# A change to a kernel

A Trainium2 kernel in raw Bass. Each change is traced through the code before it is run; then its result is given, and at the end why.

## The inputs

From the reference program:

~~~python
D_MODEL = 2048
BATCH = 1
SEQ = 256
DEPTH = 1
DEC_BATCH = 8
DEC_SEQ = 1
PAST_LEN = 256
PAGE_SIZE = 128
HEAD_DIM = 128
HEADS_PER_GROUP = 4
GROUPS = ((128, 1), (512, 4), (2048, 16))
N_GROUPS = len(GROUPS)
SUB_WIN = 128
ATT_W = HEADS_PER_GROUP * HEAD_DIM
ATT_SCALE = HEAD_DIM ** -0.5
D_CONV = D_MODEL // 2
CONV_W = 3
D_FF = 5632
ROPE_THETA = 10000.0
EPS = 1e-6
IN_SIZES = (D_CONV,) * 3 + (ATT_W,) * (3 * N_GROUPS) + (D_MODEL,) * 2
D_IN_PROJ = sum(IN_SIZES)
IN_SPLITS = tuple(int(s) for s in np.cumsum(IN_SIZES)[:-1])
kernel_name = 'hybrid_shortconv_dilated_swa_decoder_step'
_drawn_inputs = setup_inputs
def setup_inputs(seed: int = 0) -> dict:
    key = jax.random.key(seed)
    ks = jax.random.split(key, 20)
    f32 = jnp.float32
    def nrm(k, shape, scale):
        return jax.random.normal(k, shape, f32) * scale
    w_eff = [min(win, PAST_LEN) for win, _ in GROUPS]
    kv_shape = lambda w: (DEPTH, DEC_BATCH, w, 2, HEADS_PER_GROUP, HEAD_DIM)
    return {
        'x_prompt': nrm(ks[0], (BATCH, SEQ, D_MODEL), 1.0),
        'x_sample': nrm(ks[1], (DEC_BATCH, DEC_SEQ, D_MODEL), 1.0),
        'cache_kv_g1': nrm(ks[2], kv_shape(w_eff[0]), 1.0),
        'cache_kv_g2': nrm(ks[3], kv_shape(w_eff[1]), 1.0),
        'cache_kv_g3': nrm(ks[4], kv_shape(w_eff[2]), 1.0),
        'state_conv_mix': nrm(ks[5], (DEPTH, DEC_BATCH, CONV_W - 1, D_CONV), 1.0),
        'state_conv_ffn': nrm(ks[6], (DEPTH, DEC_BATCH, CONV_W - 1, D_FF), 1.0),
        'norm_mix': 1.0 + nrm(ks[7], (DEPTH, D_MODEL), 0.02),
        'w_in': nrm(ks[8], (DEPTH, D_MODEL, D_IN_PROJ), D_MODEL ** -0.5),
        'conv_mix_w': nrm(ks[9], (DEPTH, CONV_W, D_CONV), CONV_W ** -0.5),
        'w_conv_out': nrm(ks[10], (DEPTH, D_CONV, D_MODEL), D_CONV ** -0.5),
        'w_attn_out': nrm(ks[11], (DEPTH, ATT_W, D_MODEL), ATT_W ** -0.5),
        'w_out': nrm(ks[12], (DEPTH, D_MODEL, D_MODEL), D_MODEL ** -0.5),
        'norm_ffn': 1.0 + nrm(ks[13], (DEPTH, D_MODEL), 0.02),
        'w_ffn_in': nrm(ks[14], (DEPTH, D_MODEL, 2 * D_FF), D_MODEL ** -0.5),
        'ffn_conv_w': nrm(ks[15], (DEPTH, CONV_W, D_FF), CONV_W ** -0.5),
        'ffn_conv_b': nrm(ks[16], (DEPTH, D_FF), 0.01),
        'w_ffn_down': nrm(ks[17], (DEPTH, D_FF, D_MODEL), D_FF ** -0.5),
        'norm_final': 1.0 + nrm(ks[18], (D_MODEL,), 0.02),
    }
def setup_inputs(seed=0):
    import zlib
    import numpy as np
    out = dict(_drawn_inputs(seed))
    spreads = {}
    factors = {'norm_ffn': 2.869, 'ffn_conv_b': 8.0, 'norm_final': 2.818}
    for name, (base, spread) in spreads.items():
        noise = np.random.default_rng([zlib.crc32(name.encode()), seed]).standard_normal(out[name].shape)
        drawn = base * np.exp(spread * noise) if base else spread * noise
        out[name] = __import__('jax').numpy.asarray(drawn.astype(out[name].dtype))
    for name, factor in factors.items():
        out[name] = (out[name] * factor).astype(out[name].dtype)
    return out
~~~

## The kernel

This version passes the check below. Parts that the changes do not touch are left out, as marked.

~~~python
from contextlib import ExitStack
import numpy as np
import concourse.bass as bass
from concourse import mybir
F32 = mybir.dt.float32
F32R = mybir.dt.float32r
ALU = mybir.AluOpType
ACT = mybir.ActivationFunctionType
AX_X = mybir.AxisListType.X
P = 128
D_MODEL = 2048
D_CONV = 1024
D_FF = 5632
HEADS = 4
HEAD_DIM = 128
GROUPS = ((128, 1), (512, 4), (2048, 16))
NG = len(GROUPS)
# ... lines 18 to 20 left out
SEQ = 256
BATCH = 8
PAST = 256
T = SEQ + BATCH
# ... lines 25 to 28 left out
KT = D_MODEL // P
CT = D_CONV // P
FT = D_FF // P
GW = 512
RING = 4
AHEAD = 3
TILES = GW // P
# ... lines 36 to 42 left out
GROUP0, QUAD0 = {}, {}
# ... lines 44 to 46 left out
    GROUP0[_name], QUAD0[_name] = _g, _c // RING
# ... lines 48 to 53 left out
for _n, (_name, _j) in enumerate(WOVEN):
    MIX_AT[_name, _j] = (GROUP0["mix"] + _n, QUAD0["mix"] + _c // RING, _c % RING)
    _c += N_MODEL if _name == "gate_b" else N_ATT
assert QUAD0["mix"] + _c // RING == QUAD0["w_out"]
# ... lines 58 to 62 left out
STRIP = P // HEADS
TURNS = 2 * (P // STRIP) ** 2
SCORE, EXP, NORM, TURN, OUT = 5, 6, 7, 9, 11
OUT_PIECES = ((0, 1), (1, 3), (3, 6), (6, 10), (10, 14), (14, 16))
TOKENS = ((0, 0), (P, 0), (T - P, 2 * P - (T - P)))
# ... lines 68 to 76 stand in the diff
UNIT_KEYS = 2 * P + (NG - 1) * P
MASK_N = 2 * UNIT_KEYS
ST = 2 + 2 * BATCH
def trunk_program(nc, x_fm, w_in, w_conv_out, w_attn_out, w_out, w_ffn_in, w_ffn_down, params, rope_tab,
                  masks, ident_in, st_mix_in, st_ffn_in, caches, q_new, kv_new,
                  y_out, p_kv, s_kv, conv_state_out, ffn_state_out):
    with ExitStack() as ctx:
        def sem(name):
            return ctx.enter_context(nc.semaphore(name))
        base = -(-nc.sbuf_base // 64) * 64
        size = {F32: 4, F32R: 4}
        cursor = [base]
        def place(name, shape, dt=F32, at=None):
            off = cursor[0] if at is None else at
            n = size[dt] * int(np.prod(shape[1:]))
            t = nc.alloc_sbuf_tensor_at(name, list(shape), dt, offset=off)
            if at is None:
                cursor[0] = off + -(-n // 32) * 32
            return t
# ... lines 96 to 100 left out
        raw = place("raw", [P, RING, 2, GW])
# ... lines 102 to 104 left out
        h_hi, h_lo = place_rows("h_rows", KT)
# ... lines 106 to 110 left out
        part = place("part", [P, 2, T])
        par = place("par", [P, PAR_N])
        ident = place("ident", [P, P])
        ones = place("ones", [P, P])
        st_at = cursor[0]
# ... lines 116 to 121 left out
        sc_a = place("sc_a", [ROWS_A, BATCH * HEADS])
        sc_b = place("sc_b", [ROWS_B, BATCH * HEADS])
        small = place("small", [P, 4, 2 * HEADS])
        ssmall = place("ssmall", [BATCH * HEADS, 4])
        att_tmp = place("att_tmp", [P, HEADS * BATCH])
# ... lines 127 to 133 stand in the diff
        x = place("x", [P, KT, T], at=ab_at)
        att_hi = place("att_hi", [P, HEADS, T], F32R)
        att_lo = place("att_lo", [P, HEADS, T], F32R)
        zone = cursor[0]
        qkv = place("qkv", [P, 3 * NG * HEADS, T])
        sq0 = place("sq0", [P, KT, T], at=zone + 4 * 12 * T)
        vtok = place("vtok", [P, 2, NG * HEADS * HEAD_DIM])
        mask = place("mask", [P, MASK_N])
        tmp_at = cursor[0]
        qraw = place("qraw", [P, HEADS, T])
        qswap = place("qswap", [P, HEADS, T])
        prob = place("prob", [P, UNIT_KEYS], at=tmp_at)
        prob_t = place("prob_t", [P, UNIT_KEYS], at=tmp_at + 4 * UNIT_KEYS)
# ... lines 147 to 150 left out
        tap_tmp = place("tap_tmp", [P, FT, BATCH], at=cursor[0])
# ... lines 152 to 154 left out
        cursor[0] = zone
# ... lines 156 to 168 left out
        cursor[0] = mix_at
# ... lines 170 to 173 left out
        end_d = cursor[0]
        cursor[0] = zone
# ... lines 176 to 180 left out
        yg = place("yg", [P, KT, T], at=h_at)
        end_e = cursor[0]
        assert max(end_b, end_c, end_d, end_e) <= nc.sbuf_usable_end, (end_b, end_c, end_d, end_e, nc.sbuf_usable_end)
        acc = ctx.enter_context(nc.psum_tensor("acc", [P, TILES, 512], F32))
        side = ctx.enter_context(nc.psum_tensor("side", [P, 4 * 512], F32))
        SCORES, TURNED, HEAD_OUT = 0, 2 * 512, 3 * 512 + 256
        STATS = 3 * 512
        holds = sem("holds")
        raw_landed = [sem(f"raw_landed{i}") for i in range(RING)]
# ... lines 190 to 196 stand in the diff
        x_landed = [sem(f"x_landed{i}") for i in range(KT // 2)]
        par_landed, rot_landed, mask_landed, ident_landed, st_landed = (
            sem("par_landed"), sem("rot_landed"), sem("mask_landed"), sem("ident_landed"), sem("st_landed"))
        last_squared = sem("last_squared")
        h_hi_ready, h_lo_ready, squared, part_ready = sem("h_hi_ready"), sem("h_lo_ready"), sem("squared"), sem("part_ready")
        two_added, part_cleared = sem("two_added"), sem("part_cleared")
        r_spread, joined = sem("r_spread"), sem("joined")
        sumsq_ready, ms_ready, r2_ready, r_ready = sem("sumsq_ready"), sem("ms_ready"), sem("r2_ready"), sem("r_ready")
        ones_ready, zpad_ready = sem("ones_ready"), sem("zpad_ready")
        eps_ready, root_ready = sem("eps_ready"), sem("root_ready")
        rot_r_ready, swapped, rope_parts, roped = sem("rot_r_ready"), sem("swapped"), sem("rope_parts"), sem("roped")
        vtok_ready = sem("vtok_ready")
        scores_done, masked, negmax_ready, exp_ready, rsum_ready, prob_ready = (
            sem("scores_done"), sem("masked"), sem("negmax_ready"), sem("exp_ready"), sem("rsum_ready"), sem("prob_ready"))
        turned, prob_t_ready, head_done, att_f_ready, att_hi_ready, att_ready = (
            sem("turned"), sem("prob_t_ready"), sem("head_done"), sem("att_f_ready"), sem("att_hi_ready"), sem("att_ready"))
        tap2, tap1, conv_y, conv_yr, ab_hi_ready, ab_ready, z_kept = (
            sem("tap2"), sem("tap1"), sem("conv_y"), sem("conv_yr"), sem("ab_hi_ready"), sem("ab_ready"), sem("z_kept"))
        base_step, base_ready = sem("base_step"), sem("base_ready")
        gathered, srow_done, srow_ready, rows_sent, own_out = (
            sem("gathered"), sem("srow_done"), sem("srow_ready"), sem("rows_sent"), sem("own_out"))
        v_landed, kq_landed, prod_ready, scored = sem("v_landed"), sem("kq_landed"), sem("prod_ready"), sem("scored")
        sturned, snegated, smax_ready, sexp_ready, srsum_ready, sprob_ready, spt_done, spt_ready, shead_done = (
            sem("sturned"), sem("snegated"), sem("smax_ready"), sem("sexp_ready"), sem("srsum_ready"),
            sem("sprob_ready"), sem("spt_done"), sem("spt_ready"), sem("shead_done"))
        pt_zeroed, srows_ready, sturned_back = (
            sem("pt_zeroed"), sem("srows_ready"), sem("sturned_back"))
        satt_f, satt_hi, satt_ready = sem("satt_f"), sem("satt_hi"), sem("satt_ready")
        gate_a_ready, gate_b_ready = sem("gate_a_ready"), sem("gate_b_ready")
        mixed, t_hi_ready, t_ready, x_back = sem("mixed"), sem("t_hi_ready"), sem("t_ready"), sem("x_back")
        fz_kept, ftap2, ftap1, fconv, fsilu, fscaled, f_hi_ready, f_ready = (
            sem("fz_kept"), sem("ftap2"), sem("ftap1"), sem("fconv"), sem("fsilu"), sem("fscaled"),
            sem("f_hi_ready"), sem("f_ready"))
        yg_ready, y_ready = sem("yg_ready"), sem("y_ready")
        kv_stored, cache_copied, state_stored, y_stored = sem("kv_stored"), sem("cache_copied"), sem("state_stored"), sem("y_stored")
        def wait_tile(eng, group, quad, n, m):
            if m < TILES - 1:
                eng.wait_ge(tile_done, (TILES - 1) * group + m + 1)
            else:
                eng.wait_ge(slots_free, 4 * quad + RING + n)
        def wait_taken(eng, group, m):
            eng.wait_ge(psum_free, TILES * group + TILES + m + 1)
        def held(eng):
            eng.sem_inc(holds, 1)
        def tiles(t, first, n=1):
            return t[:, bass.ds(first, n), :]
        def over_tiles(row, n=TILES):
# ... lines 244 to 255 stand in the diff
                    held(sp)
                src = weights[k0 * P:(k0 + 2) * P, bass.ds(col, GW)].rearrange("(k p) n -> p k n", p=P)
                sp.dma_start(raw[:, s % RING], src).then_inc(raw_landed[s % RING], 16)
            def group(weights, n, col, quad, s0=0, k0=0):
# ... lines 260 to 276 stand in the diff
                col = (0, 2 * D_CONV, D_CONV)[i % 3] + GW * (i // 3)
                group(w_in, N_MODEL, col, QUAD0["ucb"] + 2 * i)
            gate_col = 3 * D_CONV + 9 * ATT_W
            with sp.Fori(0, 4) as i:
                group(w_in, N_MODEL, GW * i + gate_col, 2 * i + QUAD0["gate_a"])
            with sp.Fori(0, 4) as i:
                group(w_conv_out, N_CONV, GW * i, i + QUAD0["conv_out"])
            for name, j in WOVEN:
                _, quad, s0 = MIX_AT[name, j]
                if name == "gate_b":
                    group(w_in, N_MODEL, GW * j + (gate_col + D_MODEL), quad, s0=s0)
                else:
                    group(w_attn_out, N_ATT, GW * j, quad, s0=s0)
            with sp.Fori(0, 4) as i:
                group(w_out, N_MODEL, GW * i, 2 * i + QUAD0["w_out"])
            for half, pairs, n, first in (("a", PAIRS_A, N_DOWN_A, 0), ("b", PAIRS_B, N_DOWN_B, PAIRS_A)):
# ... lines 293 to 295 left out
                with sp.Fori(0, 2) as i:
                    quad = (2 * n // RING) * i + QUAD0["down_" + half]
                    group(w_ffn_down, n, 2 * GW * i, quad, k0=TILES * first)
                    group(w_ffn_down, n, 2 * GW * i + GW, quad, s0=n, k0=TILES * first)
            for n, (q0, q1) in enumerate(OUT_PIECES):
                sp.wait_ge(y_ready, n + 1)
                sp.dma_start(y_out[:, q0:q1, :], yg[:, q0:q1, :]).then_inc(y_stored, 16)
            sp.wait_ge(y_stored, 16 * len(OUT_PIECES))
            sp.wait_ge(kv_stored, 16 * NG)
            sp.wait_ge(own_out, 16 * NG)
            sp.wait_ge(cache_copied, 16 * NG * BATCH)
            sp.wait_ge(state_stored, 32)
        @block.scalar
        def _(act):
            def hi(quad, s):
                act.wait_ge(raw_landed[s % RING], 16 * quad + 16 * (s // RING + 1))
                act.wait_ge(slots_free, 4 * quad + s + 1)
                act.activation(w_hi[:, s % RING], raw[:, s % RING], ACT.Copy).then_inc(hi_ready, 1)
# ... lines 314 to 354 stand in the diff
            square_rows(1)
            act.wait_ge(par_landed, 16)
            def rope_inputs(group, unit, wait):
                for m in range(TILES):
                    wait_tile(act, group, 2 * group, N_MODEL, m)
# ... lines 360 to 362 left out
                wait_taken(act, group, TILES - 1)
                for dst, src in ((0, 64), (64, 0)):
                    act.activation(qswap[dst:dst + 64, :, :], qraw[src:src + 64, :, :], ACT.Copy).then_inc(swapped, 1)
# ... lines 366 to 386 left out
            def probs_out(u):
                act.wait_ge(turned, u + 1)
                act.activation(prob_t[:, :], side[:, TURNED:TURNED + UNIT_KEYS], ACT.Copy).then_inc(prob_t_ready, 1)
            for slot in range(6 * N_MODEL):
                hi(QUAD0["ucb"], slot + AHEAD)
                if slot == NG + 1:
                    act.wait_ge(srow_done, 1)
                    act.activation(srow[:, :, :].rearrange("p a d -> p (a d)"),
                                   side[0:NG * HEADS * BATCH, 1024:1024 + 3 * HEAD_DIM], ACT.Copy).then_inc(srow_ready, 1)
                for j in range(2):
                    if slot == 24 * j + 17:
                        for m in range(TILES):
                            wait_taken(act, GROUP0["ucb"] + 3 * j + 1, m)
                            act.activation(yb[:, m, :], zb[:, m, 2:2 + T], ACT.Copy,
                                           scale=par_col(PAR_CW + 2 * CT + 4 * j + m)).then_inc(tap2, 1)
                    if slot == 24 * j + 23:
                        wait_taken(act, GROUP0["ucb"] + 3 * j + 2, TILES - 1)
# ... lines 404 to 409 left out
            def gate(name, i, out, ready, early=0):
                his(2 * i + QUAD0[name], 0, N_MODEL + early)
                wait_taken(act, i + GROUP0[name], TILES - 1)
                held(act)
                act.activation(tiles(out, 4 * i, 4), tiles(out, 4 * i, 4), ACT.Sigmoid).then_inc(ready, 1)
# ... lines 415 to 449 left out
            attn_out_group(2, 1)
            his(MIX_AT["attn_out", 3][1], MIX_AT["attn_out", 3][2], MIX_AT["attn_out", 3][2] + 1)
            mix_hi(2)
            attn_out_group(3, 1)
# ... lines 454 to 460 stand in the diff
            def ffn_pair(half, pair0, i, peeled):
                quad, g = 4 * i + QUAD0["ffn_" + half], 2 * i + GROUP0["ffn_" + half]
                p = i + pair0
                his(quad, 0, 7)
# ... lines 465 to 467 left out
                for m in range(TILES):
                    wait_taken(act, g, m)
                    held(act)
                    act.activation(fy[:, m, :], fz[:, m, 2:2 + T], ACT.Identity, bias=par_col(4 * p + (PAR_FB + m)),
                                   scale=par_col(4 * p + (PAR_FW + 2 * FT + m))).then_inc(ftap2, 1)
# ... lines 473 to 478 left out
                act.activation(tiles(f_hi, 4 * i, 4), ff[:, :, :], ACT.Copy).then_inc(f_hi_ready, 1)
# ... lines 480 to 488 left out
            def scale_rows(first, n):
                for q in range(first, first + n):
                    act.activation(yg[:, q, :], x[:, q, :], ACT.Copy, scale=par_col(PAR_GF + q)).then_inc(yg_ready, 1)
            for j in range(4):
# ... lines 493 to 495 left out
                act.wait_ge(part_ready, 8 + j)
                for m in range(TILES):
                    wait_taken(act, GROUP0["down_b"] + j, m)
# ... lines 499 to 504 left out
            act.wait_ge(sumsq_ready, 3)
            act.activation(r_tok[:, :], side[:, 0:3 * 512:512], ACT.Sqrt, bias=eps[:, 0:1], scale=1.0 / D_MODEL).then_inc(root_ready, 1)
            scale_rows(KT - 1, 1)
        @block.vector
        def _(dve):
            def lo(quad, s):
                dve.wait_ge(hi_ready, 4 * quad + s + 1)
                dve.tensor_tensor(w_lo[:, s % RING], raw[:, s % RING], w_hi[:, s % RING].bitcast(F32),
                                  ALU.subtract).then_inc(lo_ready, 1)
            def los(quad, s0, s1):
                for s in range(s0 + AHEAD, s1 + AHEAD):
                    lo(quad, s)
            def take_tiles(take, quad=None, s=None):
                for m in range(TILES):
# ... lines 519 to 528 stand in the diff
                dve.wait_ge(squared, q + (4 * norm + 1))
                if norm or q:
                    dve.wait_ge(part_ready, q + 4 * norm)
# ... lines 532 to 537 stand in the diff
            def row_factor(norm):
                dve.wait_ge(sumsq_ready, norm + 1)
                dve.tensor_scalar(r2[:, :], side[:, STATS:STATS + T], 1.0 / D_MODEL, EPS, ALU.mult,
                                  ALU.add).then_inc(ms_ready, 1)
# ... lines 542 to 562 stand in the diff
                dve.tensor_tensor(out, qraw[:, :, :], over_tiles(rot_r[:, 0, :]), ALU.mult).then_inc(rope_parts, 1)
                dve.tensor_tensor(qswap[:, :, :], qswap[:, :, :], over_tiles(rot_r[:, 1, :]), ALU.mult).then_inc(rope_parts, 1)
                dve.wait_ge(rope_parts, 2 * unit + 2)
                dve.tensor_tensor(out, out, qswap[:, :, :], ALU.add).then_inc(roped, 1)
            def qkv_body(g, peeled, turn=None):
                quad = 6 * g
                if peeled:
# ... lines 570 to 575 stand in the diff
                    dve.wait_ge(r_ready, 1)
                    dve.wait_ge(rot_landed, 16)
                    dve.tensor_tensor(rot_r[:, :, :], rot[:, :, :], over_tiles(r[:, :], 2), ALU.mult).then_inc(rot_r_ready, 1)
                    dve.wait_ge(rot_r_ready, 1)
                else:
# ... lines 581 to 595 left out
            def turn_values(g, first, last):
                for n in range(first, last):
                    half, d, to = n // 16, n // 4 % 4, n % 4
# ... lines 599 to 608 left out
            dve.wait_ge(par_landed, 16)
            for slot in range(6 * N_MODEL):
# ... lines 611 to 616 left out
                group, j = GROUP0["ucb"] + slot // N_MODEL, slot // 24
                if slot == 24 * j + 7:
                    def take_u(m):
                        wait_tile(dve, group, 2 * group, N_MODEL, m)
                        dve.tensor_tensor(ub[:, m, :], acc[:, m, 0:T], r2[:, :], ALU.mult).then_inc(psum_free, 1)
                    take_tiles(take_u, QUAD0["ucb"], slot)
                if slot == 24 * j + 15:
# ... lines 624 to 626 left out
                    wait_taken(dve, group - 1, TILES - 1)
                    def take_c(m):
                        wait_tile(dve, group, 2 * group, N_MODEL, m)
                        dve.tensor_tensor(zb[:, m, 2:2 + T], acc[:, m, 0:T], ub[:, m, :], ALU.mult).then_inc(psum_free, 1)
                    take_tiles(take_c, QUAD0["ucb"], slot)
                for u in range(2 * HEADS):
                    h, odd = u // 2, u % 2
                    if slot == 5 * u + SCORE:
# ... lines 635 to 637 left out
                        dve.scalar_tensor_tensor(prob[:, :], side[:, SCORES:SCORES + UNIT_KEYS], -SCALE,
                                                 mask[:, UNIT_KEYS * odd:UNIT_KEYS * (odd + 1)],
                                                 ALU.mult, ALU.add).then_inc(masked, 1)
# ... lines 641 to 648 left out
                    if slot == 5 * u + OUT:
                        cols = slice(odd, SEQ, 2)
                        dve.wait_ge(head_done, u + 1)
                        dve.tensor_copy(att_f[:, :], side[:, HEAD_OUT:HEAD_OUT + P]).then_inc(att_f_ready, 1)
# ... lines 653 to 657 left out
                if slot == 24 * j + 18:
                    for m in range(TILES):
                        dve.wait_ge(tap2, 4 * j + m + 1)
                        dve.scalar_tensor_tensor(yb[:, m, 0:SEQ], zb[:, m, 1:1 + SEQ], par_col(PAR_CW + CT + 4 * j + m),
                                                 yb[:, m, 0:SEQ], ALU.mult, ALU.add).then_inc(tap1, 1)
                if slot == 24 * j + 19:
                    for m in range(TILES):
                        dve.wait_ge(tap1, 4 * j + m + 1)
                        dve.scalar_tensor_tensor(yb[:, m, 0:SEQ], zb[:, m, 0:SEQ], par_col(PAR_CW + 4 * j + m),
                                                 yb[:, m, 0:SEQ], ALU.mult, ALU.add).then_inc(conv_y, 1)
                    dve.wait_ge(base_ready, 1)
                    dve.tensor_tensor(yb[:, :, SEQ:T], yb[:, :, SEQ:T], base_mix[:, 4 * j:4 * j + 4, :],
                                      ALU.add).then_inc(conv_y, 1)
# ... lines 671 to 682 left out
            def take_gate(name, i, out):
                def take(m):
                    wait_tile(dve, i + GROUP0[name], 2 * i + QUAD0[name], N_MODEL, m)
# ... lines 686 to 690 left out
            with fetched_loop(mybir.EngineType.DVE, 0, 4) as i:
# ... lines 692 to 697 left out
                for n, (out, prod) in enumerate(((sc_a, k_a), (sc_b, k_b))):
                    los(quad, 5 + n, 6 + n)
                    dve.wait_ge(prod_ready, 2 * i + 1 + n)
                    dve.tensor_reduce(out[:, bass.ds(2 * HEADS * i, 2 * HEADS)],
                                      prod[:, :, :].rearrange("p b (h d) -> p (b h) d", h=HEADS),
                                      AX_X, ALU.add).then_inc(scored, 1)
                take_gate("gate_a", i, gate_a)
            def conv_group(i, begun=0):
                quad = QUAD0["conv_out"]
                los(quad, N_CONV * i + begun, N_CONV * (i + 1) - 1)
                def take_a(m):
                    wait_tile(dve, i + GROUP0["conv_out"], quad, N_CONV * (i + 1), m)
# ... lines 710 to 715 left out
            dve.tensor_scalar(sprob[:, :], side[0:BATCH * HEADS, 0:SAMPLE_KEYS], -SCALE, None, ALU.mult).then_inc(snegated, 1)
# ... lines 717 to 735 left out
            def attn_out_group(j):
# ... lines 737 to 746 left out
                dve.tensor_tensor(tf[:, j % 2], tf[:, j % 2], gate_a[:, 4 * j:4 * j + 4, :], ALU.add).then_inc(mixed, 1)
# ... lines 748 to 750 left out
            dve.tensor_copy(srows[:, :], side[:, 1024:1024 + HEAD_DIM]).then_inc(srows_ready, 1)
# ... lines 752 to 769 left out
            take_gate_b(3)
            attn_out_group(2)
            attn_out_group(3)
            def add_to_x(tile, group, quad, n, last=False):
# ... lines 774 to 780 stand in the diff
                                      ALU.add).then_inc(psum_free, 1)
                take_tiles(take, quad, None if last else n - 1)
            dve.wait_ge(x_back, 16)
            clear_sum(1)
# ... lines 785 to 792 stand in the diff
                los(quad, 0, 6)
                if peeled:
                    row_factor(1)
                los(quad, 6, N_MODEL - 1)
# ... lines 797 to 805 left out
                for m in range(TILES):
                    dve.wait_ge(ftap2, 4 * p + m + 1)
                    dve.scalar_tensor_tensor(fy[:, m, 0:SEQ], fz[:, m, 1:1 + SEQ], par_col(4 * p + (PAR_FW + FT + m)),
                                             fy[:, m, 0:SEQ], ALU.mult, ALU.add).then_inc(ftap1, 1)
                los(quad, N_MODEL + 2, N_MODEL + 3)
                for m in range(TILES):
                    dve.wait_ge(ftap1, 4 * p + m + 1)
                    dve.scalar_tensor_tensor(fy[:, m, 0:SEQ], fz[:, m, 0:SEQ], par_col(4 * p + (PAR_FW + m)),
                                             fy[:, m, 0:SEQ], ALU.mult, ALU.add).then_inc(fconv, 1)
                dve.tensor_tensor(fy[:, :, SEQ:T], fy[:, :, SEQ:T], tiles(base_ffn, 4 * p, 4), ALU.add).then_inc(fconv, 1)
# ... lines 816 to 833 left out
            with fetched_loop(mybir.EngineType.DVE, 0, 2) as i:
                quad = (2 * N_DOWN_A // RING) * i + QUAD0["down_a"]
                for half in range(2):
                    los(quad, N_DOWN_A * half, N_DOWN_A * (half + 1) - 1)
                    add_to_x(8 * i + 4 * half, 2 * i + (half + GROUP0["down_a"]), quad, N_DOWN_A * (half + 1))
            with fetched_loop(mybir.EngineType.DVE, 0, PAIRS_B) as i:
                ffn_pair("b", PAIRS_A, i, False)
            clear_sum(2)
            for j in range(4):
                quad = QUAD0["down_b"] + (2 * N_DOWN_B // RING) * (j // 2)
# ... lines 844 to 851 stand in the diff
            dve.wait_ge(root_ready, 1)
            dve.reciprocal(r_tok[:, :], r_tok[:, :]).then_inc(r_ready, 1)
            dve.wait_ge(r_spread, 1)
            for q0, q1 in OUT_PIECES:
                dve.wait_ge(yg_ready, q1)
                dve.tensor_tensor(yg[:, q0:q1, :], yg[:, q0:q1, :], over_tiles(side[:, STATS:STATS + T], q1 - q0),
                                  ALU.mult).then_inc(y_ready, 1)
        @block.tensor
        def _(pe):
# ... lines 861 to 864 left out
            def chunk(quad, s, group, first, last, m_hi, m_lo, kt):
                pe.wait_ge(lo_ready, 4 * quad + s + 1)
                slot = s % RING
                if not first and not last:
                    for k in range(2):
                        high, low = backwards(m_hi[:, kt + k, :]), backwards(m_lo[:, kt + k, :])
                        for w, row in ((w_hi, high), (w_lo, high), (w_hi, low)):
                            for m in range(TILES):
                                mm = pe.matmul(backwards(acc[:, m, 0:T]), w[:, slot, k, m * P:(m + 1) * P], row,
                                               start=False, stop=False)
                    mm.then_inc(slots_free, 1)
                    return
                for m in range(TILES):
                    if first:
                        pe.wait_ge(psum_free, TILES * group + m + 1)
                    cols = slice(m * P, (m + 1) * P)
                    out = backwards(acc[:, m, 0:T])
                    for k in range(2):
                        pe.matmul(out, w_hi[:, slot, k, cols], backwards(m_hi[:, kt + k, :]), start=first and k == 0, stop=False)
                        pe.matmul(out, w_hi[:, slot, k, cols], backwards(m_lo[:, kt + k, :]), start=False, stop=False)
                        mm = pe.matmul(out, w_lo[:, slot, k, cols], backwards(m_hi[:, kt + k, :]), start=False, stop=last and k == 1)
                    if last and m < TILES - 1:
                        mm.then_inc(tile_done, 1)
                mm.then_inc(slots_free, 1)
            def early_chunk(s):
                for k, hi_done, lo_done in ((0, half_hi, half_lo), (1, hi_ready, lo_ready)):
# ... lines 891 to 893 left out
                    pe.wait_ge(h_hi_ready, tile + 1)
# ... lines 895 to 902 left out
                    for m in range(TILES):
                        mm = pe.matmul(backwards(acc[:, m, 0:T]), w_lo[:, s, k, m * P:(m + 1) * P], high, start=False, stop=False)
                mm.then_inc(slots_free, 1)
            def run(quad, group, n, m_hi, m_lo, s0=0, ready=None, counts=None):
                for s in range(n):
                    if ready is not None:
# ... lines 909 to 918 stand in the diff
                    if stats is not None and s == stats_at:
                        row_sums(stats)
                    chunk(quad, s0 + s, group, s == 0, s == N_MODEL - 1, h_hi, h_lo, 2 * s)
            pe.wait_ge(ones_ready, 1)
            for _ in range(WARM_UP):
                pe.matmul(side[:, 0:P], ones[:, :], ones[:, :], start=True, stop=True)
            for s in range(EARLY):
                early_chunk(s)
            h_run(0, 0, start=EARLY)
# ... lines 928 to 932 left out
            def scores(u):
                h, odd = u // 2, slice(u % 2, SEQ, 2)
                if u == 0:
                    pe.wait_ge(psum_free, TILES * GROUP0["ucb"] + TILES)
# ... lines 937 to 939 left out
                for g in range(NG):
                    keys, first, n = (slice(0, SEQ), 0, SEQ) if g == 0 else (odd, P * (g + 1), P)
                    mm = pe.matmul(side[:, SCORES + first:SCORES + first + n],
                                   qkv[:, 12 * g + h, odd], qkv[:, 12 * g + 4 + h, keys], start=True, stop=True)
                mm.then_inc(scores_done, 1)
            def turn_probs(u):
# ... lines 946 to 950 left out
                for b in range(UNIT_KEYS // P):
                    mm = pe.transpose(side[:, TURNED + P * b:TURNED + P * (b + 1)], prob[:, P * b:P * (b + 1)], ident[:, :])
                mm.then_inc(turned, 1)
            def head_out(u):
# ... lines 955 to 959 left out
                for b, (g, kb) in enumerate(blocks):
                    mm = pe.matmul(side[:, HEAD_OUT:HEAD_OUT + P],
                                   vtok[:, kb, (g * HEADS + h) * HEAD_DIM:(g * HEADS + h + 1) * HEAD_DIM],
                                   prob_t[:, P * b:P * (b + 1)], start=b == 0, stop=b == len(blocks) - 1)
                mm.then_inc(head_done, 1)
            pe.wait_ge(ident_landed, 16)
            for slot in range(6 * N_MODEL):
                if slot == NG + 1:
                    pe.wait_ge(gathered, 3)
                    for a in range(3):
                        mm = pe.transpose(side[0:NG * HEADS * BATCH, 1024 + HEAD_DIM * a:1024 + HEAD_DIM * (a + 1)],
                                          sgath[:, a, :], ident[:, :])
                    mm.then_inc(srow_done, 1)
# ... lines 973 to 989 left out
            pe.transpose(side[0:nbh, 0:ROWS_A], sc_a[:, :], ident[0:ROWS_A, 0:ROWS_A]).then_inc(sturned, 1)
            pe.transpose(side[0:nbh, ROWS_A:SAMPLE_KEYS], sc_b[:, :], ident[0:ROWS_B, 0:ROWS_B]).then_inc(sturned, 1)
            conv_group(1)
            pe.wait_ge(sprob_ready, 1)
            pe.transpose(side[0:ROWS_A, 512:512 + nbh], sprob[:, 0:ROWS_A], ident[0:nbh, 0:nbh]).then_inc(spt_done, 1)
            pe.transpose(side[0:ROWS_B, 544:544 + nbh], sprob[:, ROWS_A:SAMPLE_KEYS], ident[0:nbh, 0:nbh]).then_inc(spt_done, 1)
# ... lines 996 to 999 left out
            for b in range(BATCH):
                for n, (pt, v) in enumerate(((pt_a, v_a), (pt_b, v_b))):
                    for h in range(HEADS):
                        mm = pe.matmul(side[STRIP * h:STRIP * (h + 1), 1024:1024 + HEAD_DIM],
                                       pt[:, h, STRIP * b:STRIP * (b + 1)], v[:, b, HEAD_DIM * h:HEAD_DIM * (h + 1)],
                                       start=b + n == 0, stop=b + n == BATCH)
            mm.then_inc(shead_done, 1)
# ... lines 1007 to 1045 left out
            def token_sums(squares, first=False, last=False):
                for c, (t0, _) in enumerate(TOKENS):
                    mm = pe.matmul(side[:, 512 * c:512 * c + P], squares[:, t0:t0 + P], ones[:, :], start=first, stop=last)
# ... lines 1049 to 1051 left out
            for m in range(1, TILES):
                pe.wait_ge(last_squared, m + 1)
                mm = token_sums(fsq[:, m, :], last=m == TILES - 1)
# ... lines 1055 to 1058 left out
            for c, (t0, skip) in enumerate(TOKENS):
                mm = pe.matmul(side[:, STATS + t0 + skip:STATS + t0 + P], r_tok[:, c:c + 1].to_broadcast([P, P]), ident[:, skip:P],
                               start=True, stop=True)
            mm.then_inc(r_spread, 1)
        @block.gpsimd
        def _(pool):
            pool.memset(eps[:, :], EPS).then_inc(eps_ready, 1)
            pool.memset(ones[:, :], 1.0).then_inc(ones_ready, 1)
            pool.memset(zb[:, :, 0:2], 0.0).then_inc(zpad_ready, 1)
            pool.wait_ge(x_landed[-1], 16)
# ... lines 1069 to 1082 left out
            pool.wait_ge(par_landed, 16)
            for n, (state, out, tiles_n, col) in enumerate(((st_mix, base_mix, CT, PAR_CW), (st_ffn, base_ffn, FT, PAR_FW))):
# ... lines 1085 to 1091 left out
                pool.tensor_tensor(out[:, :, :], out[:, :, :], tap_tmp[:, 0:tiles_n, :], ALU.add).then_inc(base_ready, 1)
# ... lines 1093 to 1097 left out
            pool.wait_ge(psum_free, TILES * GROUP0["ucb"] + TILES)
            pool.wait_ge(roped, 2 * NG)
            pool.wait_ge(base_ready, 2)
            for a in range(3):
                src = qkv[:, :, SEQ:T].rearrange("p (g a h) b -> p a g h b", g=NG, a=3)[:, a]
                pool.tensor_copy(sgath[:, a, :].rearrange("p (g h b) -> p g h b", g=NG, h=HEADS), src).then_inc(gathered, 1)
# ... lines 1104 to 1116 left out
            for j in range(2):
                wait_taken(pool, GROUP0["ucb"] + 3 * j + 1, TILES - 1)
# ... lines 1119 to 1150 left out
                pool.wait_ge(scored, 2 * i)
                load_keys(i)
            pool.wait_ge(scored, 8)
            load_values(1)
            for i in range(2, 4):
# ... lines 1156 to 1162 stand in the diff
                                   ALU.subtract).then_inc(t_ready, 1)
            def keep_ffn_state(p, group):
                wait_taken(pool, group, TILES - 1)
                pool.tensor_copy(keep_ffn[:, bass.ds(4 * p, 4), 0:2], fz[:, :, SEQ:SEQ + 2]).then_inc(fz_kept, 1)
                pool.tensor_copy(keep_ffn[:, bass.ds(4 * p, 4), 2 + BATCH:ST], fz[:, :, 2 + SEQ:2 + T]).then_inc(fz_kept, 1)
            with pool.Fori(0, PAIRS_A) as i:
                keep_ffn_state(i, 2 * i + GROUP0["ffn_a"])
                copy_cache(i + 2)
            with pool.Fori(0, PAIRS_B) as i:
                keep_ffn_state(i + PAIRS_A, 2 * i + GROUP0["ffn_b"])
            pool.wait_ge(fz_kept, 2 * (PAIRS_A + PAIRS_B))
            pool.dma_start(ffn_state_out, keep_ffn[:, :, :]).then_inc(state_stored, 16)
def rope_table():
    half = HEAD_DIM // 2
    inv = (np.float32(THETA) ** (-np.arange(half, dtype=np.float32) / half)).astype(np.float32)
    pos = np.concatenate([np.arange(SEQ), np.full(BATCH, PAST)]).astype(np.float32)
# ... lines 1179 to 1181 left out
def mask_table():
    out = []
    for odd in range(2):
        q = np.arange(odd, SEQ, 2)[:, None]
        for g, (_, d) in enumerate(GROUPS):
            k = np.arange(SEQ)[None, :] if g == 0 else np.arange(odd, SEQ, 2)[None, :]
            dist = q - k
            ok = (dist >= 0) & (dist <= SUB_WIN * d) & (dist % d == 0)
            out.append(np.where(ok, 0.0, 1e30))
    return np.concatenate(out, axis=1).astype(np.float32)
def kernel(**inputs):
    import concourse.bacc as _bacc
    from concourse.bass_utils import run_bass_kernel_spmd as _run
    a = {k: np.asarray(v) for k, v in inputs.items()}
    def per_feature(v):
        v = v.reshape(*v.shape[:-1], -1, P)
# ... lines 1198 to 1208 stand in the diff
    }
    for g in range(NG):
        c = a[f"cache_kv_g{g + 1}"][0]
        fed[f"cache{g}"] = c.reshape(BATCH, c.shape[1], 2 * ATT_W)
    nc = _bacc.Bacc("TRN2", target_bir_lowering=False, num_devices=1)
    fed = {n: np.ascontiguousarray(v) for n, v in fed.items()}
# ... lines 1215 to 1217 left out
    y = dram("y_out", (P, KT, T))
    p_kv = [dram(f"p_kv{g}", (2 * HEADS, HEAD_DIM, min(w, SEQ))) for g, (w, _) in enumerate(GROUPS)]
    s_kv = [dram(f"s_kv{g}", (BATCH, min(w, PAST), 2 * ATT_W)) for g, (w, _) in enumerate(GROUPS)]
# ... lines 1221 to 1223 left out
    trunk_program(nc, aps["x_fm"], aps["w_in"], aps["w_conv_out"], aps["w_attn_out"], aps["w_out"], aps["w_ffn_in"],
# ... lines 1225 to 1241 left out
    return tuple(np.ascontiguousarray(o) for o in out)
~~~

## The check

Each version is built for the chip and then run in the instruction-level simulator with its race detector on. The run must end, and the outputs must be finite and agree with the reference within bounds. A version can fail by a data race, a semaphore race, a deadlock, NaN or inf, wrong values, a read of memory that it has not written, or a refusal by the build. The simulator fills memory that was never written with NaN and refuses most reads of bytes that still belong to an earlier tile. The race detector takes semaphore waits and drains, with what follows from them, as order. Queue order serves between TensorE's matmuls and transposes, except in the row-tile case below; on another engine it does not order a compute instruction's write after an earlier compute instruction's read, whatever the distance. It also counts as data races, when nothing orders them, two engines on one PSUM bank and 32-partition quadrant, reads included; two matmuls from different row tiles of one tiling mode into one bank and quadrant; and two Pool instructions in which different Q7 cores both read or both write the same 16 partitions, the cores being counted from each operand's start partition. A wait on an engine's compute instruction covers its earlier compute instructions. Most reads of SBUF or PSUM bytes last written under another tensor's name are refused, padding included.

## Change 1, to the kernel above

~~~diff
--- before.py
+++ after.py
@@ -68,9 +68,9 @@
 STATS_CHUNK = N_MODEL + 4
 EARLY = 3
 KEEP_WARM = 3
-WARM_UP = 10
-PAR_G1, PAR_G2, PAR_GF = 0, KT, 2 * KT
-PAR_CW = 3 * KT
+WARM_UP = 9
+PAR_G2, PAR_GF = 0, KT
+PAR_CW = 2 * KT
 PAR_FW = PAR_CW + 3 * CT
 PAR_FB = PAR_FW + 3 * FT
 PAR_N = PAR_FB + FT
@@ -127,7 +127,9 @@
         r_tok = place("r_tok", [P, len(TOKENS)])
         eps = place("eps", [P, 1])
         sprob = place("sprob", [BATCH * HEADS, SAMPLE_KEYS])
+        g1 = place("g1", [P, KT])
         ab_at = cursor[0]
+        led_row = place("led_row", [P, KT + T], at=ab_at - 4 * KT)
         ab_hi = place("ab_hi", [P, CT, T], F32R)
         ab_lo = place("ab_lo", [P, CT, T], F32R)
         x_in = place("x_in", [P, KT, T], at=ab_at)
@@ -190,7 +192,7 @@
         hi_ready, lo_ready = sem("hi_ready"), sem("lo_ready")
         half_landed = [sem(f"half_landed{s}") for s in range(EARLY)]
         half_hi, half_lo = sem("half_hi"), sem("half_lo")
-        x_first_landed, g1_landed = sem("x_first_landed"), sem("g1_landed")
+        x_first_landed = sem("x_first_landed")
         slots_free = sem("slots_free")
         tile_done = sem("tile_done")
         psum_free = sem("psum_free")
@@ -244,12 +246,13 @@
             return row.unsqueeze(1).to_broadcast([P, n, T])
         def par_col(col):
             return par[:, bass.ds(col, 1)]
+        def gain(norm, tile):
+            return par_col(PAR_G2 + tile) if norm else g1[:, tile:tile + 1]
         def fetched_loop(engine, start, end):
             return nc.Fori(start, end, engines=(engine,), hint_back_edge=True)
         block = ctx.enter_context(nc.Block())
         @block.sync
         def _(sp):
-            sp.dma_start(par[:, PAR_G1:KT], params[:, PAR_G1:KT]).then_inc(g1_landed, 16)
             def load(weights, k0, col, quad, s, wait=True):
                 if wait:
                     sp.wait_ge(lo_ready, 4 * quad + s - RING + 1)
@@ -260,17 +263,22 @@
                 for s in range(n):
                     load(weights, k0 + 2 * s, col, quad, s0 + s)
             qkv_col = 3 * D_CONV
-            sp.dma_start(x_in[:, 0, :], x_fm[:, 0, :]).then_inc(x_first_landed, 16)
-            sp.dma_start(x_in[:, 1, :], x_fm[:, 1, :]).then_inc(x_landed[0], 16)
+            def x_tiles(q, n):
+                return x_fm[:, KT + T * q:KT + T * (q + n)].rearrange("p (q t) -> p q t", q=n)
+            def half(q, k):
+                sp.dma_start(raw[:, q, k], w_in[(2 * q + k) * P:(2 * q + k + 1) * P, qkv_col:qkv_col + GW]
+                             ).then_inc((half_landed[q], raw_landed[q])[k], 16)
+            sp.dma_start(led_row[:, :], x_fm[:, 0:KT + T]).then_inc(x_first_landed, 16)
+            sp.dma_start(x_in[:, 1, :], x_fm[:, KT + T:KT + 2 * T]).then_inc(x_landed[0], 16)
             for q in range(1, KT // 2):
-                sp.dma_start(x_in[:, 2 * q:2 * q + 2, :], x_fm[:, 2 * q:2 * q + 2, :]).then_inc(x_landed[q], 16)
-                if 1 < q < EARLY:
-                    for k in range(2):
-                        sp.dma_start(raw[:, q, k], w_in[(2 * q + k) * P:(2 * q + k + 1) * P, qkv_col:qkv_col + GW]
-                                     ).then_inc((half_landed[q], raw_landed[q])[k], 16)
-                elif q >= EARLY:
+                if q < EARLY:
+                    half(q, 0)
+                sp.dma_start(x_in[:, 2 * q:2 * q + 2, :], x_tiles(2 * q, 2)).then_inc(x_landed[q], 16)
+                if q < EARLY:
+                    half(q, 1)
+                else:
                     load(w_in, 2 * q, qkv_col, 0, q, wait=q >= RING)
-            sp.dma_start(par[:, KT:PAR_N], params[:, KT:PAR_N]).then_inc(par_landed, 16)
+            sp.dma_start(par[:, :], params).then_inc(par_landed, 16)
             with sp.Fori(1, 9) as i:
                 group(w_in, N_MODEL, GW * i + qkv_col, 2 * i)
             for i in range(6):
@@ -314,41 +322,39 @@
             def his(quad, s0, s1):
                 for s in range(s0 + AHEAD, s1 + AHEAD):
                     hi(quad, s)
-            def split_rows(norm, src, first, par0, n=TILES):
+            def split_rows(norm, src, first, n=TILES):
                 for m in range(n):
                     if norm:
                         wait_taken(act, first["group"], m)
                         held(act)
                     act.activation(tiles(h_hi, first["tile"] + m), tiles(src, first["tile"] + m), ACT.Copy,
-                                   scale=par_col(first["tile"] + (par0 + m))).then_inc(h_hi_ready, 1)
+                                   scale=gain(norm, first["tile"] + m)).then_inc(h_hi_ready, 1)
             def inverse_root(norm):
                 act.wait_ge(r2_ready, norm + 1)
                 act.activation(r[:, :], r2[:, :], ACT.Sqrt).then_inc(r_ready, 1)
-            for q in range(2):
-                for k in range(2):
-                    act.dma_start(raw[:, q, k], w_in[(2 * q + k) * P:(2 * q + k + 1) * P, 3 * D_CONV:3 * D_CONV + GW]
-                                  ).then_inc((half_landed[q], raw_landed[q])[k], 16)
+            for k in range(2):
+                act.dma_start(raw[:, 0, k], w_in[k * P:(k + 1) * P, 3 * D_CONV:3 * D_CONV + GW]
+                              ).then_inc((half_landed[0], raw_landed[0])[k], 16)
             act.wait_ge(ones_ready, 1)
             act.activation(small[:, 3, 0:1], ones[:, 0:1], ACT.Copy)
-            act.wait_ge(g1_landed, 16)
             def half(q, k):
                 landed, ready = ((half_landed[q], half_hi), (raw_landed[q], hi_ready))[k]
                 act.wait_ge(landed, 16)
                 act.activation(w_hi[:, q, k], raw[:, q, k], ACT.Copy).then_inc(ready, 1)
             def square_rows(q):
                 act.activation(sq0[:, 4 * q:4 * q + 4, :], x_in[:, 4 * q:4 * q + 4, :], ACT.Square).then_inc(squared, 1)
-            for k, landed in enumerate((x_first_landed, x_landed[0])):
-                act.wait_ge(landed, 16)
-                split_rows(0, x_in, {"tile": k}, PAR_G1, 1)
-                half(0, k)
-            for q in range(1, KT // 2):
+            for q in range(EARLY):
+                for k in range(2):
+                    if q == 0:
+                        act.wait_ge((x_first_landed, x_landed[0])[k], 16)
+                    elif k == 0:
+                        act.wait_ge(x_landed[q], 16)
+                    split_rows(0, x_in, {"tile": 2 * q + k}, 1)
+                    half(q, k)
+            for q in range(EARLY, KT // 2):
                 act.wait_ge(x_landed[q], 16)
-                split_rows(0, x_in, {"tile": 2 * q}, PAR_G1, 2)
-                if q < EARLY:
-                    half(q, 0)
-                    half(q, 1)
-                else:
-                    hi(0, q)
+                split_rows(0, x_in, {"tile": 2 * q}, 2)
+                hi(0, q)
             hi(0, N_MODEL)
             square_rows(0)
             hi(0, N_MODEL + 1)
@@ -454,7 +460,7 @@
             mix_hi(3)
             with fetched_loop(mybir.EngineType.Activation, 0, 4) as i:
                 his(2 * i + QUAD0["w_out"], 0, N_MODEL)
-                split_rows(1, x, {"tile": 4 * i, "group": i + GROUP0["w_out"]}, PAR_G2)
+                split_rows(1, x, {"tile": 4 * i, "group": i + GROUP0["w_out"]})
                 act.wait_ge(part_ready, i + 4)
                 held(act)
                 act.activation(sq[:, :, :], tiles(x, 4 * i, 4), ACT.Square).then_inc(squared, 1)
@@ -519,10 +525,10 @@
                     if m == 1 and s is not None:
                         los(quad, s, s + 1)
                     take(m)
-            def split_rows(src, tile, ready0, par0, n=TILES):
+            def split_rows(norm, src, tile, n=TILES):
                 for m in range(n):
-                    dve.wait_ge(h_hi_ready, tile + (ready0 + m + 1))
-                    dve.scalar_tensor_tensor(tiles(h_lo, tile + m), tiles(src, tile + m), par_col(tile + (par0 + m)),
+                    dve.wait_ge(h_hi_ready, tile + (KT * norm + m + 1))
+                    dve.scalar_tensor_tensor(tiles(h_lo, tile + m), tiles(src, tile + m), gain(norm, tile + m),
                                              tiles(h_hi, tile + m).bitcast(F32), ALU.mult,
                                              ALU.subtract).then_inc(h_lo_ready, 1)
             def sum_squares(squares, norm, q):
@@ -532,6 +538,9 @@
                 dve.tensor_tensor(part[:, :, :], part[:, :, :], squares[:, 0:2, :], ALU.add).then_inc(two_added, 1)
                 dve.wait_ge(two_added, q + (4 * norm + 1))
                 dve.tensor_tensor(part[:, :, :], part[:, :, :], squares[:, 2:4, :], ALU.add).then_inc(part_ready, 1)
+            def join_sums(norm):
+                dve.wait_ge(part_ready, 4 * norm + 4 - norm // 2)
+                dve.tensor_tensor(part[:, 0, :], part[:, 0, :], part[:, 1, :], ALU.add).then_inc(joined, 1)
             def clear_sum(norm):
                 dve.memset(part[:, :, :], 0.0).then_inc(part_cleared, 1)
                 dve.wait_ge(part_cleared, norm + 1)
@@ -542,21 +551,17 @@
                 dve.wait_ge(ms_ready, norm + 1)
                 dve.reciprocal(r2[:, :], r2[:, :]).then_inc(r2_ready, 1)
             clear_sum(0)
-            dve.wait_ge(g1_landed, 16)
             def half(q, k):
                 ready, done = ((half_hi, half_lo), (hi_ready, lo_ready))[k]
                 dve.wait_ge(ready, q + 1)
                 dve.tensor_tensor(w_lo[:, q, k], raw[:, q, k], w_hi[:, q, k].bitcast(F32), ALU.subtract).then_inc(done, 1)
-            for k in range(2):
-                split_rows(x_in, k, 0, PAR_G1, 1)
-                half(0, k)
-            for q in range(1, KT // 2):
-                split_rows(x_in, 2 * q, 0, PAR_G1, 2)
-                if q < EARLY:
-                    half(q, 0)
-                    half(q, 1)
-                else:
-                    lo(0, q)
+            for q in range(EARLY):
+                for k in range(2):
+                    split_rows(0, x_in, 2 * q + k, 1)
+                    half(q, k)
+            for q in range(EARLY, KT // 2):
+                split_rows(0, x_in, 2 * q, 2)
+                lo(0, q)
             def rope(unit, first):
                 out = tiles(qkv, first, 4)
                 dve.wait_ge(swapped, 2 * unit + 2)
@@ -570,6 +575,7 @@
                     for q in range(4):
                         lo(quad, N_MODEL + q)
                         sum_squares(sq0[:, 4 * q:4 * q + 4, :], 0, q)
+                    join_sums(0)
                     los(quad, N_MODEL + 1, STATS_CHUNK - 1)
                     row_factor(0)
                     los(quad, STATS_CHUNK - 1, N_MODEL + 4)
@@ -774,7 +780,7 @@
                 def take(m):
                     if last and m == 2:
                         dve.wait_ge(last_squared, 1)
-                        dve.wait_ge(joined, 1)
+                        dve.wait_ge(joined, 3)
                         dve.tensor_tensor(part[:, 0, :], part[:, 0, :], fsq[:, 0, :], ALU.add).then_inc(part_ready, 1)
                     wait_tile(dve, group, quad, n, m)
                     dve.tensor_tensor(tiles(x, tile + m), acc[:, m:m + 1, 0:T], tiles(x, tile + m),
@@ -785,8 +791,9 @@
             with fetched_loop(mybir.EngineType.DVE, 0, 4) as i:
                 los(2 * i + QUAD0["w_out"], 0, N_MODEL - 1)
                 add_to_x(4 * i, i + GROUP0["w_out"], 2 * i + QUAD0["w_out"], N_MODEL)
-                split_rows(x, 4 * i, KT, PAR_G2)
+                split_rows(1, x, 4 * i)
                 sum_squares(sq[:, :, :], 1, i)
+            join_sums(1)
             def ffn_pair(half, pair0, i, peeled):
                 quad, g = 4 * i + QUAD0["ffn_" + half], 2 * i + GROUP0["ffn_" + half]
                 p = i + pair0
@@ -844,8 +851,7 @@
                 s0 = N_DOWN_B * (j % 2)
                 los(quad, s0, s0 + N_DOWN_B - (AHEAD if j == 3 else 1))
                 if j == 3:
-                    dve.wait_ge(part_ready, 11)
-                    dve.tensor_tensor(part[:, 0, :], part[:, 0, :], part[:, 1, :], ALU.add).then_inc(joined, 1)
+                    join_sums(2)
                 add_to_x(4 * j, GROUP0["down_b"] + j, quad, s0 + N_DOWN_B, last=j == 3)
                 if j < 3:
                     sum_squares(fsq[:, :, :], 2, j)
@@ -909,10 +915,8 @@
                         pe.wait_ge(ready, counts[s])
                     chunk(quad, s0 + s, group, s == 0, s == n - 1, m_hi, m_lo, 2 * s)
             def row_sums(norm):
-                pe.wait_ge(part_ready, 4 * norm + 4)
-                for n in range(2):
-                    mm = pe.matmul(side[:, STATS:STATS + T], ones[:, :], part[:, n, :], start=n == 0, stop=n == 1)
-                mm.then_inc(sumsq_ready, 1)
+                pe.wait_ge(joined, norm + 1)
+                pe.matmul(side[:, STATS:STATS + T], ones[:, :], part[:, 0, :], start=True, stop=True).then_inc(sumsq_ready, 1)
             def h_run(quad, group, s0=0, norm=0, stats=None, stats_at=6, start=0):
                 for s in range(start, N_MODEL):
                     pe.wait_ge(h_lo_ready, KT * norm + 2 * s + 2)
@@ -1156,7 +1160,7 @@
                 pool.wait_ge(slots_free, RING + 4 * QUAD0["conv_out"] + N_CONV * (i - 1))
                 load_values(i)
             pool.wait_ge(slots_free, RING + 4 * QUAD0["mix"])
-            pool.dma_start(x[:, :, :], x_fm).then_inc(x_back, 16)
+            pool.dma_start(x[:, :, :], x_fm[:, KT:].rearrange("p (q t) -> p q t", q=KT)).then_inc(x_back, 16)
             for j in range(4):
                 pool.wait_ge(t_hi_ready, j + 1)
                 pool.tensor_tensor(t_lo[:, 4 * j:4 * j + 4, :], tf[:, j % 2], t_hi[:, 4 * j:4 * j + 4, :].bitcast(F32),
@@ -1198,11 +1202,12 @@
         return np.moveaxis(v, -1, 0)
     tokens = np.concatenate([a["x_prompt"][0], a["x_sample"][:, 0]])
     fed = {
-        "x_fm": per_feature(tokens).transpose(0, 2, 1),
+        "x_fm": np.concatenate([per_feature(a["norm_mix"]).reshape(P, -1),
+                                per_feature(tokens).transpose(0, 2, 1).reshape(P, -1)], axis=1),
         "w_in": a["w_in"][0], "w_conv_out": a["w_conv_out"][0], "w_attn_out": a["w_attn_out"][0],
         "w_out": a["w_out"][0], "w_ffn_in": a["w_ffn_in"][0], "w_ffn_down": a["w_ffn_down"][0],
         "params": np.concatenate([per_feature(a[n]).reshape(P, -1) for n in (
-            "norm_mix", "norm_ffn", "norm_final", "conv_mix_w", "ffn_conv_w", "ffn_conv_b")], axis=1),
+            "norm_ffn", "norm_final", "conv_mix_w", "ffn_conv_w", "ffn_conv_b")], axis=1),
         "rope_tab": rope_table(), "masks": mask_table(), "ident": np.eye(P, dtype=np.float32),
         "st_mix": per_feature(a["state_conv_mix"][0]).transpose(0, 2, 3, 1),
         "st_ffn": per_feature(a["state_conv_ffn"][0]).transpose(0, 2, 3, 1),
~~~

### Trace

1. Hunks in order.
   - Constants: `WARM_UP` goes 10 to 9, `PAR_G1` goes away, and `PAR_G2`, `PAR_GF`, `PAR_CW` move down by `KT` = 16 columns.
   - Placement: new `g1` [128, 16] sits before `ab_at`; new `led_row` [128, 280] sits at `ab_at - 64`.
   - Semaphores: `g1_landed` is removed.
   - Helpers: `gain(norm, tile)` is new.
   - Sync queue: the `par` gain load is removed, tile 0 of x arrives through `led_row`, the halves of chunks 1 and 2 are interleaved, and `par` is loaded whole.
   - Scalar: `split_rows` uses `gain`, only chunk 0 is loaded by `act`, and there is an `EARLY` loop.
   - Vector: the same split order, new `join_sums`, `joined` now counts 1, 2, 3.
   - Tensor: `row_sums` waits on `joined` and runs one matmul.
   - Pool: `x_back` source is `x_fm[:, KT:]`.
   - Host: `x_fm` is the gains followed by the tokens; `params` loses `norm_mix`.

2. Parameter columns. The host order is now norm_ffn (0..15), norm_final (16..31), conv_mix_w from 32. `PAR_G2, PAR_GF = 0, KT` and `PAR_CW = 2 * KT` give 0, 16, 32. `PAR_FW`, `PAR_FB` and `PAR_N` follow from these. `params` and `par` shrink together, by 64 bytes a partition. That matches.

3. DRAM layout of `x_fm`. It is [128, 16 + 16*264]. Tile q starts at column 16 + 264q. `x_fm[:, KT + T:KT + 2 * T]` is 280..543, tile 1. `x_tiles(2, 2)` is 16 + 528 to 16 + 1056, tiles 2 and 3. `x_tiles(14, 2)` ends at 16 + 264*16, the last column. The `x_back` view splits 4224 columns as q=16, t=264. All correct. The `dram` creation from `fed` is in omitted lines 1215 to 1217.

4. SBUF addresses. `g1` takes 64 bytes, a multiple of 32, so `ab_at` = address of `g1` + 64. `at=ab_at - 4 * KT` is `ab_at` - 64, the address of `g1` exactly. `led_row` holds 280 floats: the first 16 lie on `g1`, the next 264 on `x_in[:, 0, :]`, since `x_in` is placed at `ab_at`. Geometrically the values land where they are wanted. Space: +64 bytes for `g1`, -64 for `par`, so no net growth.

5. Who writes the bytes of `g1`, and under which name? The only printed DMA that supplies the gains is `sp.dma_start(led_row[:, :], x_fm[:, 0:KT + T])`. No printed line writes `g1[...]`. The bytes of x tile 0 likewise come from that DMA only: the next one writes `x_in[:, 1, :]`, and the loop starts at q = 1 with `x_in[:, 2:4, :]`. So `x_in[:, 0, :]` is also never written under its own name.
   First reads: the Scalar engine in `for q in range(EARLY)`, q = 0, k = 0, waits `x_first_landed` 16, then runs `split_rows(0, x_in, {"tile": 0}, 1)`. That is one activation with input `tiles(x_in, 0)` and scale `g1[:, 0:1]`. Both operands cover bytes last written under `led_row`. The check says that most reads of bytes last written under another tensor's name are refused.
   Can anything restore the names? `place` calls `nc.alloc_sbuf_tensor_at` separately for `g1`, `led_row` and `x_in`; they are three tensors, not views of one. The `bitcast` views elsewhere keep their tensor; these do not. Nothing between the DMA and the activation rewrites those bytes. The suspicion stands: the read is refused, and it is reached on every schedule, since this activation is the first one on x.

6. Ordering of that same data, in case the name rule did not apply. `act` waits the full 16 on `x_first_landed`, a semaphore used by one DMA. `dve` reads `g1` and `x_in` tile 0 after `h_hi_ready` 1, which follows that activation. Dropping `g1_landed` therefore leaves no unordered read. Tile 1 is covered by `x_landed[0]` in the k = 1 branch, and tiles 4 and 5 by `x_landed[2]` at k = 0.

7. Weight halves. For q = 0, `act` issues both; for q = 1 and 2, `sp` issues `half(q, 0)` and `half(q, 1)`. Each semaphore `half_landed[q]`, `raw_landed[q]` gets 16 from one DMA. `load(..., q=3, wait=False)` fills ring slot 3; q = 4 waits `lo_ready` 1, which `half(0, 1)` on Vector gives. Vector reaches it after `h_hi_ready` 2 and `hi_ready` 1, both produced by Scalar without waiting on q = 4. The q = 5 load waits `lo_ready` 2 and q = 6 waits 3, from the early loop. No cycle.

8. `join_sums`. The wait is `4 * norm + 4 - norm // 2`: 4, 8, 11. At norm 2 the first three quads give 9, 10, 11, so 11 is right. `joined` becomes 1, 2, 3. `row_sums(0)` waits 1, `row_sums(1)` waits 2, and the last add waits `joined` 3. The join follows completion of the last `part` writer, so its same-engine read is ordered.
   Is the later `clear_sum(1)` ordered after TensorE read `part`? `row_factor(0)` waits `sumsq_ready` 1, incremented by that matmul, before it. `clear_sum(2)` follows `row_factor(1)` in the peeled pair likewise.
   The single matmul with `start=True, stop=True` writes 264 columns in one bank and sums part 0, which already contains part 1.
   Could TensorE starve? In the peeled qkv body `join_sums(0)` stands before `row_factor(0)` and needs only `part_ready` 4. `join_sums(1)` stands before `ffn_pair`. Neither waits on TensorE output that depends on it. The TensorE wait for norm 2 is in omitted lines 1049 to 1051.

9. `WARM_UP` 9 removes one overwriting matmul on `side[:, 0:P]` with no semaphore; nothing counts it. The `small[:, 3, 0:1]` copy is unchanged.

10. Weighing. Arithmetic, counts and ordering close. The fault is the alias: the gains and the first x tile are written as `led_row` and read as `g1` and `x_in`. It is met at the first Scalar activation on x, before any output. The forecast is a refused read of another tensor's bytes.

Verdict before the run: it reads memory that it has not written, or goes out of bounds (chance of passing: 6 in 100).

### Result

The version read memory that it had not written, or went out of bounds.

~~~text
RuntimeError: Attempt to read data for sbuf tensor x_in_78 (id: 35) accessed memory that's potentially conflicting with
  - led_row_75 (line 92, 
~~~

## Trying a fix

Step 5 found this: the refused read is of `x_in_78` (id 35), the conflicting owner `led_row_75`. Its line 92 is the allocation in `place`; the text is cut there. One allocation must back gains and x tiles; `g1` has the same slip, so both become views.

~~~diff
--- before.py
+++ after.py
@@ -128,10 +128,12 @@
         eps = place("eps", [P, 1])
         sprob = place("sprob", [BATCH * HEADS, SAMPLE_KEYS])
-        g1 = place("g1", [P, KT])
-        ab_at = cursor[0]
-        led_row = place("led_row", [P, KT + T], at=ab_at - 4 * KT)
+        ab_at = cursor[0] + 4 * KT
+        cursor[0] = ab_at
         ab_hi = place("ab_hi", [P, CT, T], F32R)
         ab_lo = place("ab_lo", [P, CT, T], F32R)
-        x_in = place("x_in", [P, KT, T], at=ab_at)
+        led = place("led", [P, KT + KT * T], at=ab_at - 4 * KT)
+        led_row = led[:, 0:KT + T]
+        g1 = led[:, 0:KT]
+        x_in = led[:, KT:KT + KT * T].rearrange("p (q t) -> p q t", q=KT)
         x = place("x", [P, KT, T], at=ab_at)
         att_hi = place("att_hi", [P, HEADS, T], F32R)
~~~

Every printed write and read of the gains and the input tiles now names `led`, at the same addresses. The cursor still reserves 64 bytes, so the space total and `ab_at` stay as they were, and no semaphore count changes. The new risk is that `x_in` and `g1` are views rather than tensor handles, which a left-out use might not accept. A later fault may also have been hidden, but steps 6 to 8 found the ordering sound. Chance of passing: 87 in 100.

The patched version passed the check.

The run confirms that the views are accepted, left-out uses included, and that no second fault that the check can find was hidden; the patched version was not run on a chip. The program moves the same bytes to the same addresses in the same order, so the patch only quiets the check, and it gives up nothing of the change. "One allocation must back gains and x tiles" is too strong: two DMAs under the names read would also pass the naming rule, at the cost of the merged load.

## Why change 1 failed

The deciding rule is the check's: most reads of bytes last written under another tensor's name are refused, and three separate `alloc_sbuf_tensor_at` calls make three names whatever their addresses. In the passing kernel two separate DMAs wrote `x_in[:, 0, :]` and `par[:, PAR_G1:KT]` under the names read.

Only the checker objects: by the code's addresses the right bytes land, and the wait for the full 16 orders them, as the Trainium skill's DMA page requires. The failing version was not run on a chip.

The trace in hindsight. The forecast was right, and step 5 decided it. Step 4's arithmetic holds: 16 + 264 = 280 floats, with `g1` 64 bytes below `ab_at`.

Steps 3 and 8 leaned on left-out lines for the `dram` creation and for TensorE's norm 2 wait. The patched version keeps those changes and passes, which settles both doubts for the simulator only.

To carry over. When a change merges two loads into one DMA through a new tensor laid over existing ones, check that every read of the bytes it wrote, until they are written again, uses that tensor or a view of it; matching addresses do not satisfy this checker.
